# A change to a kernel

A Trainium2 kernel in raw Bass. Each change is traced through the code before it is run; then its result is given, and at the end why.

## The inputs

From the reference program:

~~~python
D_MODEL = 1024
BATCH = 1
SEQ = 1024
DEPTH = 2
DEC_BATCH = 8
DEC_SEQ = 4
PAST_LEN = 8192
PAGE_SIZE = 128
N_MIXERS = 2
BRANCH = D_MODEL
HEAD_DIM = 128
N_HEADS = BRANCH // HEAD_DIM
HEAD_DK = HEAD_DIM
HEAD_DV = HEAD_DIM
CONV_W = 3
HGRN_CHUNK = 64
N_CONV_LAYERS = (DEPTH + 1) // 2
N_HGRN_LAYERS = DEPTH // 2
RMS_EPS = 1e-6
LOG_F_FLOOR = -20.0
kernel_name = "hybrid_shortconv_hgrn2_decode_step"
_drawn_inputs = setup_inputs
def setup_inputs(seed: int = 0) -> dict:
    key = jax.random.key(seed)
    ks = jax.random.split(key, 11)
    E = BRANCH
    return {
        "x_prompt": jax.random.normal(ks[0], (BATCH, SEQ, D_MODEL), jnp.float32),
        "x_sample": jax.random.normal(ks[1], (DEC_BATCH, DEC_SEQ, D_MODEL), jnp.float32),
        "state_conv": jax.random.normal(ks[2], (N_CONV_LAYERS, DEC_BATCH, CONV_W - 1, E), jnp.float32),
        "state_hgrn": 0.5 * jax.random.normal(ks[3], (N_HGRN_LAYERS, DEC_BATCH, N_HEADS, HEAD_DK, HEAD_DV), jnp.float32),
        "norm_pre": 1.0 + 0.05 * jax.random.normal(ks[4], (DEPTH, D_MODEL), jnp.float32),
        "w_in": jax.random.normal(ks[5], (DEPTH, D_MODEL, 4 * E), jnp.float32) * D_MODEL ** -0.5,
        "conv_w": jax.random.normal(ks[6], (N_CONV_LAYERS, CONV_W, E), jnp.float32) * CONV_W ** -0.5,
        "hgrn_lb_logits": 0.5 * jax.random.normal(ks[7], (N_HGRN_LAYERS, E), jnp.float32),
        "hgrn_onorm": 1.0 + 0.05 * jax.random.normal(ks[8], (N_HGRN_LAYERS, HEAD_DV), jnp.float32),
        "w_out": jax.random.normal(ks[9], (DEPTH, E, D_MODEL), jnp.float32) * E ** -0.5,
        "norm_post": 1.0 + 0.05 * jax.random.normal(ks[10], (DEPTH, D_MODEL), jnp.float32),
    }
def setup_inputs(seed=0):
    import zlib
    import numpy as np
    out = dict(_drawn_inputs(seed))
    spreads = {}
    factors = {}
    for name, (base, spread) in spreads.items():
        noise = np.random.default_rng([zlib.crc32(name.encode()), seed]).standard_normal(out[name].shape)
        drawn = base * np.exp(spread * noise) if base else spread * noise
        out[name] = __import__('jax').numpy.asarray(drawn.astype(out[name].dtype))
    for name, factor in factors.items():
        out[name] = (out[name] * factor).astype(out[name].dtype)
    return out
~~~

## The kernel

This version passes the check below. Parts that the changes do not touch are left out, as marked.

~~~python
from contextlib import ExitStack
import concourse.bass as bass
from concourse import mybir
F32 = mybir.dt.float32
F32R = mybir.dt.float32r
U8 = mybir.dt.uint8
ALU = mybir.AluOpType
ACT = mybir.ActivationFunctionType
AX = mybir.AxisListType
P = 128
HP = P // 2
D = 1024
KT = D // P
NP = 1024
NB, NS = 8, 4
NSAMP = NB * NS
T = NP + NSAMP
CH = T // 3
# ... lines 19 to 28 left out
TT = CK + 1
# ... lines 30 to 32 left out
HT, QT = T // 2, T // 4
NQ = 4
KH = KT // 2
# ... lines 36 to 40 left out
class Events:
    def __init__(self, sem, names, last=None):
        self.sem, self.names = sem, list(names)
        self.index = {n: k for k, n in enumerate(self.names)}
        self.last = {n: k for k, n in enumerate(last)} if last else self.index
        self.cursor = 0
    def now(self, name):
        round_, k = divmod(self.cursor, len(self.names))
        index = self.last if round_ >= WRITTEN - 1 else self.index
        assert index[name] == k, (name, k)
        self.cursor += 1
        return self.sem
    def many(self, *names):
        for n in names:
            self.now(n)
        return self.sem, len(names)
    def at(self, round_, name):
        index = self.last if isinstance(round_, int) and round_ == KT - 1 else self.index
        return round_ * len(self.names) + index[name] + 1
def build(nc, x_prompt, x_sample, state_conv, state_hgrn, norm_pre, w_in, conv_w, lb_logits, onorm,
          w_out, norm_post, y_prompt, y_sample, conv_p, conv_s, hgrn_p, hgrn_s):
    ctx = ExitStack()
    with ctx:
        def sb(name, shape, dt=F32):
            return ctx.enter_context(nc.sbuf_tensor(name, shape, dt))
        def sem(name):
            return ctx.enter_context(nc.semaphore(name))
        REG = 2 * KT * T
        SLOT = 2 * KH * HT
        reg_a = sb("reg_a", [P, REG], F32R)
        reg_b_at = nc.sbuf_base
        reg_b = sb("reg_b", [P, REG], F32R)
        ARENA = 11800
        arena_at = nc.sbuf_base
        arena = sb("arena", [P, ARENA])
# ... lines 76 to 84 left out
        B_OP = {"m1": operand(reg_a, 0), "m2": operand(reg_a, 1), "m6": operand(reg_a, 2), "m7": operand(reg_a, 3),
                "m5": operand(reg_b, 0), "m4": operand(reg_b, 1), "m3": operand(reg_b, 2)}
        o_raw = nc.alloc_sbuf_tensor_at("o_raw", [P, KT * T], F32, offset=reg_b_at + 4 * 3 * SLOT)
        h_raw = o_raw[:, :].rearrange("p (k t) -> p k t", k=KT)
        def wout_tile(reg, m):
            if m < 2:
                return [wsplit[:, m, i].rearrange("p k c -> p (k c)") for i in range(2)]
            at = 2 * (m - 2) * D
            return [reg[:, at + i * D:at + (i + 1) * D] for i in range(2)]
        ident = sb("ident", [P, P])
        cst = sb("cst", [P, 65])
        PRE, POST, CW, LBL, ONRM = 0, 2 * KT, 4 * KT, 7 * KT, 8 * KT
# ... lines 97 to 101 left out
        bmask = sb("bmask", [P, NB])
        small = sb("small", [P, 48])
        class Plan:
            def __init__(self, at=0):
                self.at = at
            def take(self, n):
                self.at += n
                assert self.at <= ARENA, self.at
                return arena[:, self.at - n:self.at]
        pl = Plan(SLOT)
        c_st = pl.take(KT * 2 * NB)
        c_last = pl.take(KT * 18)
# ... lines 114 to 121 stand in the diff
        pl = Plan(WORK)
        UL = 2 + NP
        c_u = pl.take(UL + NB * (NS + 2))
        c_acc = pl.take(T)
        c_m1 = pl.take(HT)
        c_gate = pl.take(T)
        c_w = pl.take(3)
        c_s3 = pl.take(KH * P)
        RING = 3 * 2 * KH * P
        ring_at = ARENA - RING
        pl.take(ring_at - pl.at)
        ring = pl.take(RING)
        LAST_P = 2 * KT
        last_s, last_p = ring[:, 0:P], ring[0:LAST_P, P:2 * P]
        w_ring = nc.alloc_sbuf_tensor_at("w_ring", [P, RING], F32R, offset=arena_at + 4 * ring_at)
        def w_block(name):
            i = PRODUCTS.index(name)
            n = 2 * KH * P
# ... lines 140 to 143 left out
            v = v.rearrange("p (s k c) -> p s k c", s=2, k=KH)
            return [v[:, s] for s in range(2)]
        A11, A12, A21, A22 = wraw[:, 1, 0:KH], wraw[:, 1, KH:], wraw[:, 0, 0:KH], wraw[:, 0, KH:]
        S3 = c_s3.rearrange("p (k c) -> p k c", k=KH)
        A_RAW = {"m1": A11, "m2": A12, "m6": A11, "m7": S3, "m5": A21, "m4": A22, "m3": A12}
        pl = Plan()
# ... lines 150 to 174 left out
        def rows_at(at):
            return arena[:, at:at + D]
        o_x = [rows_at(i * D) for i in range(3)]
        o_n = [rows_at((3 + i) * D) for i in range(2)]
        o_t = rows_at(5 * D + 224 + T)
        o_g = rows_at(8 * T + 64)
        o_tr = [rows_at(8 * T + 64 + (1 + i) * D) for i in range(2)]
        assert 8 * T + 64 + 3 * D <= ARENA
        def raw_tile(ap):
            return ap.rearrange("p (k c) -> p k c", k=KT)
        out1_top = nc.alloc_sbuf_tensor_at("w_out1_raw", [P, 4 * D], F32, offset=reg_b_at + 4 * 3 * SLOT)
        OUT1_RAW = (wraw[:, 0], wraw[:, 1], *[raw_tile(out1_top[:, i * D:(i + 1) * D]) for i in range(4)],
                    raw_tile(rows_at(5 * D)), raw_tile(rows_at(5 * D + 224 + T + D)))
        TOP_A = 12 * D
        out2_top = nc.alloc_sbuf_tensor_at("w_out2_raw", [P, 4 * D + 2 * QD], F32, offset=reg_b_at - 4 * REG + 4 * TOP_A)
        OUT2_AGAIN = (*[raw_tile(out2_top[:, i * D:(i + 1) * D]) for i in range(4)], *[raw_tile(r) for r in o_tr],
                      wraw[:, 0], wraw[:, 1])
        smp_o = sb("smp_o", [P, KT * NSAMP])
        smp_x = (arena[:, 6 * D:6 * D + QD], out2_top[:, 4 * D:4 * D + QD])
        smp_g = (o_tr[1][:, 0:QD], out2_top[:, 4 * D + QD:])
        smp_h = o_tr[1][:, QD:2 * QD]
        smp_t, smp_n = r_tt[:, 0:QD], r_tt[:, QD:2 * QD]
        same_row = r_os
        def o_part(i, half):
            rows = (wraw[:, 0].rearrange("p k c -> p (k c)"), wraw[:, 1].rearrange("p k c -> p (k c)"), r_q, r_vr)[i]
# ... lines 200 to 207 stand in the diff
        proj_done = sem("proj_done")
        bank_free = [sem(f"bank_free{i}") for i in range(4)]
        pool_ev = Events(sem("pool_ev"), ["id0", "id"] + [f"m{m}{s}" for m in MASKED for s in "abc"]
# ... lines 211 to 220 stand in the diff
        eps_set = sem("eps_set")
        K_PE, K_DVE, K_ACT = sem("const_pe"), sem("const_dve"), sem("const_act")
        F_ACT = Events(sem("first_act"), [f"g{q}" for q in range(NQ)])
        F_DVE = Events(sem("first_dve"), ["st", "cw", "a0", "a1", "a2", "last", "o"])
        W_HI = Events(sem("block_hi"), PRODUCTS)
        W_LO = Events(sem("block_lo"), ["s3", "s1", "m1", "m2", "s2", "s4", "m6", "m7", "m5", "m4", "m3"])
        M_PE = Events(sem("block_product"), [f"{m}{q}" for m in PRODUCTS for q in range(2)])
        C_ACT = Events(sem("conv_act"), [f"{s}{side}{q}" for side in "ab" for s in ("m1", "u2", "m7") for q in range(2)]
                       + ["g1", "g0"])
        PAIR = [f"c{x}{{}}{q}" for x in ("11", "22", "21") for q in range(2)]
        C_DVE = Events(sem("conv_dve"), [n.format("a") for n in PAIR] + ["u0", "u10", "u11", "st", "cw", "a0", "a1", "a2", "last"]
                       + [n.format("b") for n in PAIR[0:2]] + ["acc0"] + [n.format("b") for n in PAIR[2:]])
        O_DVE = Events(sem("conv_out_dve"), ["acc10", "acc11", "oz", "o"])
# ... lines 234 to 236 left out
        A_PO = Events(sem("out_act"), ["s0", "s1", "sd1", "sq", "sd2"])
        V_PO = Events(sem("out_dve"), ["t0", "ms", "t1", "rs", "x1", "rs2", "xn"])
        P_TR = Events(sem("turn_pe"), ["ta", "tb"])
        V_TR = Events(sem("turn_dve"), ["ga", "gb", "lo"])
        A_TR = Events(sem("turn_act"), ["hi"])
        A_P2 = Events(sem("out2_act"), ["s0", "s1", "sd1"])
        V_P2 = Events(sem("out2_dve"), ["t0", "ms", "t1", "rs", "x"])
        first_half_x = sem("first_half_x")
        Q_PE = [Events(sem("sample_pe"), ["y", "n1", "n2", "tr"]), Events(sem("sample2_pe"), ["y", "n1"])]
        Q_ACT = [Events(sem("sample_act"), ["sq", "sd", "sq2", "sd2", "hi"]), Events(sem("sample2_act"), ["sq", "sd"])]
        Q_DVE = [Events(sem("sample_dve"), ["t", "rs", "x", "rs2", "xn", "g", "lo"]),
                 Events(sem("sample2_dve"), ["t", "rs", "x"])]
# ... lines 249 to 253 left out
        V_Y = Events(sem("out2_sum"), ["y0", "y1"])
        q_sig, z_sig = sem("q_sig"), sem("z_sig")
        PR = Events(sem("rec_pe"), ["vt", "kst", "dg", "L8", "os", "us", "L16", "L64", "L32", "kt", "u", "o0", "o1"],
# ... lines 257 to 259 left out
        VR = Events(sem("rec_dve"), GATED + ["u2", "w4", "u4", "qb", "k3c", "kl", "as", "w8", "u8", "w16", "u16", "am", "w32", "c8",
# ... lines 261 to 263 left out
        AR = Events(sem("rec_act"), ["gc", "vh", "vt", "sv", "kts", "qr", "kr", "os", "sqs", "q32", "k32", "kt", "sq0", "sq1", "sd"],
# ... lines 265 to 267 left out
        E_ACT = Events(sem("last_head_act"), ["fa", "k", "qc"])
# ... lines 269 to 291 left out
        OUT_RAW = (wraw[:, 0], wraw[:, 1], *[r[:, 0:D].rearrange("p (k c) -> p k c", k=KT) for r in (r_q, r_vr, r_f)],
                   wraw[:, 0], wraw[:, 1], r_q[:, 0:D].rearrange("p (k c) -> p k c", k=KT))
# ... lines 294 to 300 left out
        def store_sample(engine, q):
            cols, own = quarter(q)
            engine.dma_start(y_sample.rearrange("b s d -> (b s) d")[:, cols], smp_x[1][own, :]).then_inc(smp_out, 16)
        VALUE_BANK = 3
        FIRST = ((0, 0), (0, 1), (1, 0), (1, 1), (0, 2), (1, 2), (2, 0), (2, 1), (2, 2))
        block = ctx.enter_context(nc.Block())
        @block.sync
        def _(sp):
            def load_w(n, src, slot, half, guard=True):
                if guard:
                    sp.wait_ge(w_lo, n - 1)
                sp.dma_start(wraw[:, slot], src).then_inc(w_in_s[slot], 16)
# ... lines 313 to 333 stand in the diff
            def load_pair(n, side, first=False):
                p = 2 * n + side
                for slot, t in ((0, 1 + 2 * side), (1, 2 * side)):
                    src = wsrc(w_in[0], n * P + (P + COL0[t]))
                    if first:
                        sp.wait_ge(w_lo, 3 + slot)
                    else:
                        sp.wait_ge(W_LO.sem, W_LO.at(p - 1, ("m4", "m3")[slot]))
# ... lines 342 to 352 left out
            def load_x(i):
                if i >= 3:
                    sp.wait_ge(V_PO.sem, V_PO.at(i - 3, "xn"))
# ... lines 356 to 359 left out
            for k in range(KT):
                if k < 2:
                    sp.wait_ge(W_LO.sem, W_LO.at(LASTP, ("m4", "m3")[k]))
# ... lines 363 to 368 left out
            for q in range(4):
                cols, own = quarter(q)
                sp.dma_start(smp_x[0][own, :], sample_x_rows(x_sample)[:, cols]).then_inc(smp_x_in[0], 16)
                sp.dma_start(smp_g[0][own, :], norm_post[0:1, cols].broadcast_to([NSAMP, QD])).then_inc(smp_g_in[0], 16)
# ... lines 373 to 377 left out
            sp.dma_start(o_g, norm_post[0:1, :].broadcast_to([P, D])).then_inc(g_in, 16)
            QC, FC, VC, ZC = 0, D, 2 * D, 3 * D
            for i in range(CK):
                if i == 0:
# ... lines 382 to 387 left out
                    for q in range(4):
                        cols, own = quarter(q)
                        sp.dma_start(x1_dram[NP:T, cols], smp_x[0][own, :]).then_inc(smp_kept, 16)
# ... lines 391 to 401 left out
            for k in range(2):
                sp.wait_ge(w_lo, NW3 - 1 + k)
# ... lines 404 to 406 left out
            sp.wait_ge(w_lo, NW3 + 1)
# ... lines 408 to 413 left out
            for k in (6, 7):
                sp.wait_ge(w_lo, NW3 + k - 4)
# ... lines 416 to 418 left out
            for q in range(4):
                cols, own = quarter(q)
                sp.dma_start(smp_x[1][own, :], x1_dram[NP:T, cols]).then_inc(smp_x_in[1], 16)
                sp.dma_start(smp_g[1][own, :], norm_post[1:2, cols].broadcast_to([NSAMP, QD])).then_inc(smp_g_in[1], 16)
# ... lines 423 to 437 left out
            sp.dma_start(o_g, norm_post[1:2, :].broadcast_to([P, D])).then_inc(g_in, 16)
# ... lines 439 to 464 left out
        def _(pool):
            pool.memset(ident[:, :], 0.0).then_inc(pool_ev.now("id0"), 1)
# ... lines 467 to 480 left out
            for g in range(3):
# ... lines 482 to 484 left out
                pool.affine_select(out=own, in_=own, compare_op=ALU.is_ge, fill=0.0, base=0,
                                   pattern=[[-NS, NB]], channel_multiplier=1).then_inc(pool_ev.now(f"b{g}b"), 1)
                pool.wait_ge(pool_ev.sem, pool_ev.at(0, f"b{g}b"))
                pool.affine_select(out=own, in_=own, compare_op=ALU.is_ge, fill=0.0, base=NS - 1,
                                   pattern=[[NS, NB]], channel_multiplier=-1).then_inc(pool_ev.now(f"b{g}c"), 1)
# ... lines 490 to 504 left out
                    pool.wait_ge(ot_done, h)
                ones = arena[:, 0:2 * T].rearrange("p (g b n) -> p g b n", g=2, n=B8)[:, :, :, B4 - 1]
                pool.memset(ones, 1.0).then_inc(pool_one, 1)
                pool.wait_ge(VR.sem, VR.at(h, "kq"))
                pool.memset(r_am, 0.0).then_inc(am_zero, 1)
            for h in range(KT):
                set_places(h)
# ... lines 512 to 527 stand in the diff
                pe.wait_ge(S_DN.sem, S_DN.at(i, "xn"))
                if i >= 2:
                    pe.wait_ge(S_DT.sem, S_DT.at(i - 2, "tb"))
                for half in range(2):
# ... lines 532 to 538 stand in the diff
                for k in range(KT):
                    rhs = [s[:, k, c * CH:(c + 1) * CH] for s in src]
                    for i, (wi, hi) in enumerate(((0, 0), (1, 0), (0, 1))):
                        mm = nc.tensor.matmul(bank[b][:, 0:CH], w[wi][:, k, :], rhs[hi],
                                              start=(k == 0 and i == 0), stop=(k == KT - 1 and i == 2))
                mm.then_inc(proj_done, 1)
            def slot(i):
                return [wsplit[:, i, 0], wsplit[:, i, 1]]
            def first_group(g):
# ... lines 548 to 575 stand in the diff
                w = w_block(name)
                for q in range(2):
                    guards(q)
                    for k in range(KH):
                        for i, (wi, hi) in enumerate(((0, 0), (1, 0), (0, 1))):
                            mm = nc.tensor.matmul(bank[banks[q]][:, 0:QT], w[wi][:, k, :],
                                                  B_OP[name][hi][:, k, q * QT:(q + 1) * QT],
                                                  start=(start and k == 0 and i == 0),
                                                  stop=(k == KH - 1 and i == 2), skip_group_check=not start)
                    mm.then_inc(M_PE.now(f"{name}{q}"), 1)
            def pair_products(j, side, first=False):
# ... lines 587 to 589 left out
                def x_free(q):
# ... lines 591 to 595 left out
                    elif side == 0:
                        if q:
                            pe.wait_ge(bank_free[3], emptied(NQ))
                    else:
                        pe.wait_ge(bank_free[q], emptied(NQ))
                def y_free(q):
# ... lines 602 to 605 left out
                    else:
                        pe.wait_ge(bank_free[2], emptied(NQ))
# ... lines 608 to 616 left out
                block_product(p, "m6", X, False, lambda q: pe.wait_ge(C_ACT.sem, C_ACT.at(j - 1, f"m1{s}{q}")))
# ... lines 618 to 623 left out
                block_product(p, "m4", Z_BANKS, False, lambda q: pe.wait_ge(C_ACT.sem, C_ACT.at(j - 1, f"m7{s}{q}")))
                block_product(p, "m3", X, False, lambda q: pe.wait_ge(C_DVE.sem, C_DVE.at(j - 1, f"c22{s}{q}")))
# ... lines 626 to 632 left out
            nc.tensor.transpose(bank[6][:, 0:P], c_last[:, LAST_P:], ident[:, :]).then_inc(tail_pe, 1)
            nc.tensor.transpose(bank[7][0:LAST_P, 0:P], c_last[:, 0:LAST_P], ident[:, :]).then_inc(tail_pe, 1)
            o0 = planes(reg_a)
            def sample_products(layer, b, raws):
                for k in range(KT):
                    for q in range(4):
                        cols, own = quarter(q)
# ... lines 640 to 656 left out
            def turn_rows(i):
                r = rows_of(i)
                pe.wait_ge(V_PO.sem, V_PO.at(i, "xn"))
# ... lines 660 to 663 left out
                for half, name in enumerate(("ta", "tb")):
                    for k in range(4):
                        kk = half * 4 + k
# ... lines 667 to 677 left out
            for k in range(KT):
                pe.wait_ge(w_lo, NW1 + k + 1)
# ... lines 680 to 700 left out
            pe.wait_ge(Q_DVE[0].sem, Q_DVE[0].at(0, "xn"))
# ... lines 702 to 719 left out
            def level(h, m, b, keys_of=r_K, queries_of=r_Q, packed=None):
                b = bank[b]
                if m >= 32:
                    for c in range(CK):
                        rows, cols = slice(c % 2 * HP, (c % 2 + 1) * HP), slice(c * HP, (c + 1) * HP)
# ... lines 725 to 841 left out
            for n, (i, c) in enumerate(FIRST):
                pe.wait_ge(w_lo, NW2 + i + 1)
                if i == 0:
                    pe.wait_ge(V_TR.sem, V_TR.at((2, 5, 7)[c], "lo"))
                    if c == NCH - 1:
                        pe.wait_ge(Q_DVE[0].sem, Q_DVE[0].at(0, "lo"))
# ... lines 848 to 870 left out
            def high(k, which=(HH, LH)):
                pe.wait_ge(w_hi, NW3 + k + 1)
# ... lines 873 to 876 left out
                for n in range(NCH):
                    if k == 0:
                        pe.wait_ge(bank_free[n], emptied(bank_use(NW3)))
                    terms(n, k, which)
            def low(k, which=(HL,)):
                pe.wait_ge(w_lo, NW3 + k + 1)
# ... lines 883 to 937 left out
            for n, i in enumerate(ORDER2):
# ... lines 939 to 952 left out
                if n == 0:
                    pe.wait_ge(o_lo, KT)
                    pe.wait_ge(w_lo, NW3 + KT)
# ... lines 956 to 959 left out
            sample_norm(1, 2 * (SAMPLE2 % 4) + 1, 0, "n1", "sq")
        @block.scalar
        def _(act):
            A = nc.scalar.activation
            def split_hi(s, half, used, dst=None):
                act.wait_ge(w_in_s[s], (half + LOADED2) * 16)
                act.wait_ge(proj_done, used)
# ... lines 967 to 976 stand in the diff
                  scale=1.0 / D).then_inc(S_AN.now("sd"), 1)
            def first_hi(t):
                act.wait_ge(w_in_s[t % 2], 16 * (t // 2 + 1))
                if t >= 2:
# ... lines 981 to 991 stand in the diff
                b = (0, 2)[q % 2]
                a, e = q * QT, min((q + 1) * QT, NP)
                ins = A(c_u[:, 2 + a:2 + e], bank[b][:, 0:e - a], ACT.Copy)
                if q == NQ - 1:
                    ins = A(us[:, :, 2:], bank[b][:, e - a:QT].rearrange("p (b s) -> p b s", b=NB), ACT.Copy)
# ... lines 997 to 1018 stand in the diff
            def sums_hi(name, event, dst):
                act.wait_ge(T_DVE.sem, T_DVE.at(0, event))
                kk, tt = {"t1": (0, 0), "t3": (0, 1), "t2": (1, 1), "t4": (1, 0)}[event]
                if event == "t4":
                    act.wait_ge(proj_done, 4 * NQ)
                A(B_OP[dst][0], h_raw[:, kk * KH:(kk + 1) * KH, tt * HT:(tt + 1) * HT],
                  ACT.Copy).then_inc(T_ACT.now(name), 1)
            def block_hi(p, name, first=False):
                if name == "m1":
                    act.wait_ge(w_in_s[1], 16 * p + 48)
                elif name == "m4":
                    act.wait_ge(w_in_s[0], 16 * p + 48)
                elif name in ("m6", "m7", "m5", "m3"):
                    act.wait_ge(W_LO.sem, W_LO.at(p, {"m6": "s2", "m7": "s3", "m5": "s1", "m3": "s4"}[name]))
                if not first:
                    act.wait_ge(M_PE.sem, M_PE.at(p - 1, f"{name}1"))
                elif name in ("m1", "m2"):
                    act.wait_ge(proj_done, 3 * NQ)
                elif name in ("m6", "m7"):
                    act.wait_ge(proj_done, 4 * NQ)
                A(w_block(name)[0], A_RAW[name], ACT.Copy).then_inc(W_HI.now(name), 1)
            first_hi(2)
            sums_hi("h5", "t1", "m5")
            sums_hi("h7", "t3", "m7")
            first_hi(3)
            for name in ("m1", "m2"):
                block_hi(0, name, True)
            sums_hi("h6", "t2", "m6")
            for q in range(NQ):
                act.wait_ge(proj_done, 3 * NQ + q + 1)
                A(c_gate[:, q * QT:(q + 1) * QT], bank[J0_BANK[q]][:, 0:QT], ACT.Sigmoid).then_inc(F_ACT.now(f"g{q}"), 1)
            for name in PRODUCTS[2:]:
                block_hi(0, name, True)
            def move(j, what, s, banks, product, dst, guard):
                p = 2 * j - 2 + "ab".index(s)
                for q in range(2):
# ... lines 1055 to 1057 left out
                    A(dst[:, q * QT:(q + 1) * QT], bank[banks[q]][:, 0:QT], ACT.Copy).then_inc(C_ACT.now(f"{what}{s}{q}"), 1)
# ... lines 1059 to 1115 left out
            def conv_o_hi(k):
# ... lines 1117 to 1121 left out
                A(planes(reg_a)[0][:, k, 0:NP], o_raw[:, k * T:k * T + NP], ACT.Copy).then_inc(oc_hi, 1)
                if k % 4 == 3:
                    A(smp_o[:, (k - 3) * NSAMP:(k + 1) * NSAMP].rearrange("p (k s) -> p k s", k=4),
                      h_raw[:, k - 3:k + 1, NP:], ACT.Copy).then_inc(smp_in, 1)
            def out_hi(k):
# ... lines 1127 to 1131 left out
                A(wout_tile(reg_b, k)[0].rearrange("p (k c) -> p k c", k=KT), OUT1_RAW[k], ACT.Copy).then_inc(w_hi, 1)
# ... lines 1133 to 1162 left out
                    act.wait_ge(P_TR.sem, P_TR.at(i - 2, "tb"))
# ... lines 1164 to 1172 left out
            def evac(kind, c, done, h, b=None):
                act.wait_ge(proj_done, done)
                src = bank[c if b is None else b][:, 0:CH]
                cols = slice(c * CH, (c + 1) * CH)
# ... lines 1177 to 1265 left out
            def rec(h, s, last, final=False):
# ... lines 1267 to 1278 left out
                        act.wait_ge(V_TR.sem, V_TR.at(CK - 1, "lo"))
# ... lines 1280 to 1296 left out
                elif s == 5:
                    act.wait_ge(PR.sem, PR.at(h, "kst"))
                    at = 0 if final else 3 * P
                    A(kv_stk[0:STK, CK * P:], bank[7][0:STK, at:at + P], ACT.Copy).then_inc(AR.now("kts"), 1)
                    if not final:
                        act.wait_ge(VR.sem, VR.at(h, "w8"))
                        for dst, src, odd, name in ((r_Q, r_f, 0, "qr"), (r_K, r_kr, 1, "kr")):
                            A(halves(dst, 16, odd), halves(src, 16, odd), ACT.Copy).then_inc(AR.now(name), 1)
                elif s == 6:
                    act.wait_ge(PR.sem, PR.at(h, "os"))
                    A(r_os[:, :], bank[7][:, 0:P], ACT.Copy).then_inc(AR.now("os"), 1)
                    act.wait_ge(AR.sem, AR.at(h, "os"))
                    A(bank[7][:, P:2 * P], r_os[:, :], ACT.Square,
                      accum_out=small[:, CK:CK + 1]).then_inc(AR.now("sqs"), 1)
# ... lines 1311 to 1324 left out
                elif s == 10:
                    act.wait_ge(PR.sem, PR.at(h, "o1"))
                    for half in range(2):
                        A(r_sq[:, half * 512:(half + 1) * 512], bank[3 + half][:, :], ACT.Square).then_inc(AR.now(f"sq{half}"), 1)
                    act.wait_ge(VR.sem, VR.at(h, "r1"))
                    A(small[:, 16:17 + CK], small[:, 0:CK + 1], ACT.Sqrt, bias=eps[:, :], scale=1.0 / P).then_inc(AR.now("sd"), 1)
# ... lines 1331 to 1333 left out
            for n, (i, c) in enumerate(FIRST):
                if n == 6:
                    for k in range(3):
                        act.wait_ge(stored[k], 16 * SLOT_ROWS[k])
                    act.wait_ge(V_TR.sem, V_TR.at(CK - 1, "lo"))
# ... lines 1339 to 1354 left out
            def move_parts(first, last):
                for n in range(first, last):
                    act.wait_ge(part_done, n + 1)
                    A(o_part(n // 2, n % 2), bank[(0, 1, 2, 3, 0, 1, 2, 0)[n]][:, :], ACT.Copy).then_inc(part_moved, 1)
            def split_out(k):
                act.wait_ge(*OUT_LANDED[k])
                act.wait_ge(proj_done, G_OUT2 if k else G_OUT2 - 3)
                A(wout_tile(reg_a, k)[0].rearrange("p (k c) -> p k c", k=KT), OUT_RAW[k], ACT.Copy).then_inc(w_hi, 1)
            act.wait_ge(VR.sem, VR.at(KT - 1, "lb"))
            for c in range(NCH):
                act.wait_ge(bank_free[c], emptied(bank_use(NW2) + 3 + 4 * (KT - 1)))
# ... lines 1366 to 1368 left out
            A(r_Q, r_q, ACT.Copy).then_inc(E_ACT.now("qc"), 1)
# ... lines 1370 to 1385 left out
            act.wait_ge(w_lo, NW3 + KT)
# ... lines 1387 to 1416 left out
                store_sample(act, q)
        @block.vector
        def _(dve):
            V = nc.vector
            def split_lo(count, s, dst=None, hi=None):
                dve.wait_ge(w_hi, count)
                d, h = (wsplit[:, s, 1], wsplit[:, s, 0]) if dst is None else (dst, hi)
# ... lines 1424 to 1451 stand in the diff
                dve.wait_ge(proj_done, 2 * q + 2)
                dve.wait_ge(bank_free[2 * q % 4], emptied(2 * q // 4 + 1))
                b = J0_BANK[(2 * q + 1) % 4]
                a, e = q * QT, min((q + 1) * QT, NP)
                ins = V.tensor_tensor(c_u[:, 2 + a:2 + e], c_u[:, 2 + a:2 + e], bank[b][:, 0:e - a], ALU.mult)
                if q == NQ - 1:
                    ins = V.tensor_tensor(us[:, :, 2:], us[:, :, 2:], bank[b][:, e - a:QT].rearrange("p (b s) -> p b s", b=NB),
                                          ALU.mult)
                ins.then_inc(bank_free[(2 * q + 1) % 4], 1)
            def first_lo(t):
# ... lines 1462 to 1492 stand in the diff
                V.tensor_copy(masks[m][:, :], st_ms[:, 64 * i:64 * i + 64])
            V.tensor_copy(mask8[:, :], st_m8)
            V.tensor_copy(mask4[:, :], st_m4[0:NSAMP, :])
            V.memset(c_u[:, 0:2], 0.0)
            def taps(j, ev, round_):
                V.tensor_copy(us[:, :, 0:2], c_st[:, bass.ds(j * 2 * NB, 2 * NB)]
                              .rearrange("p (b w) -> p b w", b=NB)).then_inc(ev.now("st"), 1)
                for w in range(3):
                    ins = V.tensor_copy(c_w[:, w:w + 1], cst[:, bass.ds(j + CW + w * KT, 1)])
# ... lines 1502 to 1504 left out
                V.tensor_scalar(accs, us[:, :, 0:NS], c_w[:, 0:1], None, ALU.mult).then_inc(ev.now("a0"), 1)
                for w in (1, 2):
# ... lines 1507 to 1509 left out
                    V.scalar_tensor_tensor(accs, us[:, :, w:w + NS], c_w[:, w:w + 1], accs, ALU.mult,
                                           ALU.add).then_inc(ev.now(f"a{w}"), 1)
                V.tensor_copy(c_last[:, bass.ds(j * 2, 2)], c_u[:, NP:NP + 2])
                V.tensor_copy(c_last[:, bass.ds(j * 16 + LAST_P, 16)].rearrange("p (b w) -> p b w", b=NB),
                              us[:, :, NS:]).then_inc(ev.now("last"), 1)
            B11, B12 = h_raw[:, 0:KH, 0:HT], h_raw[:, 0:KH, HT:]
            B21, B22 = h_raw[:, KH:, 0:HT], h_raw[:, KH:, HT:]
            def sums_lo(name, hi_name, src, dst):
                dve.wait_ge(T_ACT.sem, T_ACT.at(0, hi_name))
                V.tensor_tensor(B_OP[dst][1], src, B_OP[dst][0].bitcast(F32), ALU.subtract).then_inc(T_DVE.now(name), 1)
            def block_sums(p, *names):
                for name in names:
# ... lines 1522 to 1528 left out
                    elif name == "s2":
                        dve.wait_ge(W_LO.sem, W_LO.at(p, "m2"))
# ... lines 1531 to 1535 left out
            def block_lo(p, *names):
                for name in names:
                    dve.wait_ge(W_HI.sem, W_HI.at(p, name))
                    hi, lo = w_block(name)
                    V.tensor_tensor(lo, A_RAW[name], hi.bitcast(F32), ALU.subtract).then_inc(W_LO.now(name), 1)
# ... lines 1541 to 1543 left out
            V.tensor_tensor(B11, B12, B11, ALU.subtract).then_inc(T_DVE.now("t1"), 1)
            dve.wait_ge(T_DVE.sem, T_DVE.at(0, "t1"))
            V.tensor_tensor(B12, B22, B12, ALU.subtract).then_inc(T_DVE.now("t3"), 1)
            for c in (1, 3):
                dve.wait_ge(bank_free[c], emptied(2))
# ... lines 1549 to 1551 left out
            for q in range(NQ):
                dve.wait_ge(proj_done, 2 * NQ + q + 1)
                cols = slice(q * QT, (q + 1) * QT)
                V.tensor_tensor(c_acc[:, cols], bank[J0_BANK[q]][:, 0:QT], c_acc[:, cols], ALU.mult).then_inc(bank_free[q], 1)
            dve.wait_ge(T_DVE.sem, T_DVE.at(0, "t3"))
            V.tensor_tensor(B22, B22, B11, ALU.subtract).then_inc(T_DVE.now("t2"), 1)
            def first_gate(q):
                dve.wait_ge(F_ACT.sem, F_ACT.at(0, f"g{q}"))
                cols = slice(q * QT, (q + 1) * QT)
                V.tensor_tensor(c_gate[:, cols], bank[J0_BANK[q]][:, 0:QT], c_gate[:, cols], ALU.mult).then_inc(bank_free[q], 1)
# ... lines 1562 to 1572 left out
            for q in range(NQ):
                dve.wait_ge(bank_free[q], emptied(NQ))
            dve.wait_ge(T_DVE.sem, T_DVE.at(0, "l5"))
            V.tensor_tensor(o_raw[:, 0:T], c_gate, c_acc, ALU.mult).then_inc(F_DVE.now("o"), 1)
            V.tensor_tensor(B21, B21, B22, ALU.subtract).then_inc(T_DVE.now("t4"), 1)
            block_lo(0, "m5", "m4", "m3")
            sums_lo("l4", "h4", B21, "m4")
            def combine(j, what, s, moved, product, banks, dst, src):
                p = 2 * j - 2 + "ab".index(s)
                for q in range(2):
                    dve.wait_ge(C_ACT.sem, C_ACT.at(j - 1, f"{moved}{s}{q}"))
                    dve.wait_ge(M_PE.sem, M_PE.at(p, f"{product}{q}"))
                    cols = slice(q * QT, (q + 1) * QT)
                    V.tensor_tensor(dst[:, cols], src[:, cols], bank[banks[q]][:, 0:QT],
                                    ALU.add).then_inc(C_DVE.now(f"{what}{s}{q}"), 1)
            def conv_o_lo(k):
                dve.wait_ge(oc_hi, k + 1)
                hi, lo = planes(reg_a)
                V.tensor_tensor(lo[:, k, 0:NP], o_raw[:, k * T:k * T + NP], hi[:, k, 0:NP].bitcast(F32),
                                ALU.subtract).then_inc(oc_lo, 1)
            def out_lo(k):
                hi, lo = [w.rearrange("p (k c) -> p k c", k=KT) for w in wout_tile(reg_b, k)]
                dve.wait_ge(w_hi, NW1 + k + 1)
                V.tensor_tensor(lo, OUT1_RAW[k], hi.bitcast(F32), ALU.subtract).then_inc(w_lo, 1)
            def last_half(j):
                for q in range(2):
                    dve.wait_ge(M_PE.sem, M_PE.at(2 * j - 1, f"m3{q}"))
                    cols = slice(HT + q * QT, HT + (q + 1) * QT)
# ... lines 1601 to 1699 left out
                    V.tensor_scalar(smp_n, smp_x[0], small[:, 46:47], None, ALU.mult).then_inc(ev.now("xn"), 1)
# ... lines 1701 to 1708 left out
                    dve.wait_ge(Q_ACT[0].sem, Q_ACT[0].at(0, "hi"))
# ... lines 1710 to 1733 left out
                    dve.wait_ge(A_TR.sem, A_TR.at(i - 2, "hi"))
                    dve.wait_ge(V_TR.sem, V_TR.at(i - 2, "lo"))
# ... lines 1736 to 1744 left out
                dve.wait_ge(A_TR.sem, A_TR.at(i, "hi"))
# ... lines 1746 to 1897 left out
            def out2_lo(k):
                hi, lo = [w.rearrange("p (k c) -> p k c", k=KT) for w in wout_tile(reg_a, k)]
                dve.wait_ge(w_hi, NW3 + k + 1)
                V.tensor_tensor(lo, OUT_RAW[k], hi.bitcast(F32), ALU.subtract).then_inc(w_lo, 1)
            def rec(h, s, last, final=False):
# ... lines 1903 to 1992 left out
                elif s == 9:
                    dve.wait_ge(PR.sem, PR.at(h, "u"))
                    dve.wait_ge(s0_out, h * 16 + 16)
                    for c in range(CK):
                        cols = slice(c * P, (c + 1) * P)
# ... lines 1998 to 2020 left out
            def evac(kind, c, j):
                sig, buf = (q_sig, r_q) if kind == "q" else (z_sig, r_g)
                cols = slice(c * CH, (c + 1) * CH)
# ... lines 2024 to 2090 left out
~~~

## The check

Each version is built for the chip and then run in the instruction-level simulator with its race detector on. The run must end, and the outputs must be finite and agree with the reference within bounds. A version can fail by a data race, a semaphore race, a deadlock, NaN or inf, wrong values, a read of memory that it has not written, or a refusal by the build. The simulator fills memory that was never written with NaN and refuses most reads of bytes that still belong to an earlier tile.

## Change 1, to the kernel above

~~~diff
--- before.py
+++ after.py
@@ -114,8 +114,8 @@
         WORK = pl.at
         st_row = pl.take(D)
         st_vec = pl.take(P)
-        st_x = [pl.take(D) for _ in range(3)]
-        st_n = [pl.take(D) for _ in range(2)]
+        first_x = nc.alloc_sbuf_tensor_at("first_x", [P, KT * D], F32, offset=reg_b_at - 4 * REG + 4 * 2 * SLOT)
+        st_x = [*[first_x[:, i * D:(i + 1) * D] for i in range(KT)], pl.take(D)]
         st_lb = pl.take(4 * KT).rearrange("p (a k) -> p a k", a=4)
         st_ms = pl.take(len(MASKED) * 64)
         st_m8, st_m4 = pl.take(P), pl.take(NSAMP)
@@ -200,8 +200,8 @@
             return rows[:, half * HALF:(half + 1) * HALF]
         bank = [ctx.enter_context(nc.psum_tensor(f"bank{i}", [P, 512], F32)) for i in range(8)]
         x1_dram = nc.dram_tensor("x1_scratch", (T, D), F32, kind="Internal").ap()
-        x_in = [sem(f"x_in{i}") for i in range(3)]
-        vec_in, cst_in = sem("vec_in"), sem("cst_in")
+        x_in = [sem(f"x_in{i}") for i in range(TT)]
+        pre_in, vec_in, cst_in = sem("norm_pre_in"), sem("vec_in"), sem("cst_in")
         w_in_s = [sem(f"w_loaded{i}") for i in range(2)]
         w_hi, w_lo = sem("w_hi"), sem("w_lo")
         out_in_q, out_in_v, out_in_f = sem("w_out_in_q"), sem("w_out_in_v"), sem("w_out_in_f")
@@ -211,10 +211,10 @@
                          + [f"b{g}{s}" for g in range(3) for s in "abc"]
                          + ["d0", "d1", "d2", "e0", "e1", "e2", "qb0", "as0"])
         S_AN = Events(sem("start_act_norm"), ["sq", "sd"])
-        S_AT = Events(sem("start_act_split"), ["hi"])
+        S_AT = Events(sem("start_act_split"), ["hi0", "hi1"])
         S_DN = Events(sem("start_dve_norm"), ["rs", "xn"])
         S_DT = Events(sem("start_dve_split"), ["ta", "tb"])
-        S_LO = Events(sem("start_dve_lo"), ["lo"])
+        S_LO = Events(sem("start_dve_lo"), ["lo0", "lo1"])
         T_DVE = Events(sem("sums_dve"), ["t1", "t3", "t2", "l7", "l6", "l5", "t4", "l4"])
         T_ACT = Events(sem("sums_act"), ["h5", "h7", "h6", "h4"])
         S_PE = Events(sem("start_pe"), ["ta", "tb"])
@@ -313,21 +313,21 @@
             def load_input(i):
                 r = rows_of(i)
                 src = x_prompt[0, i * P:(i + 1) * P, :] if i < 8 else x_sample.rearrange("b s d -> (b s) d")
-                sp.dma_start(st_x[i % 3][0:r, :], src).then_inc(x_in[i % 3], 16)
-            load_input(0)
-            for src, row, n in ((norm_pre, PRE, 2), (norm_post, POST, 2), (conv_w[0], CW, 3), (lb_logits, LBL, 1)):
-                sp.dma_start(st_vec[row:row + n * KT, :], src.rearrange("l (k p) -> (l k) p", p=P)).then_inc(vec_in, 16)
-            sp.dma_start(st_vec[ONRM:ONRM + 1, :], onorm).then_inc(vec_in, 16)
-            sp.dma_start(st_row[0:2 * NB, :], state_conv[0].rearrange("b w c -> (b w) c")).then_inc(cst_in, 16)
-            for i in range(9):
-                if i >= 3:
-                    sp.wait_ge(S_DN.sem, S_DN.at(i - 3, "xn"))
-                if i:
-                    load_input(i)
-                if i == 3:
+                sp.dma_start(st_x[i][0:r, :], src).then_inc(x_in[i], 16)
+            def load_vector(src, row, n, done):
+                sp.dma_start(st_vec[row:row + n * KT, :], src.rearrange("l (k p) -> (l k) p", p=P)).then_inc(done, 16)
+            for i in range(TT):
+                load_input(i)
+                if i == 0:
+                    load_vector(norm_pre, PRE, 2, pre_in)
+                if i == 2:
                     load_w(0, wsrc(w_in[0], 0), 0, 0, False)
                 if i == 4:
                     load_w(1, wsrc(w_in[0], 2 * D), 1, 0, False)
+            for src, row, n in ((norm_post, POST, 2), (conv_w[0], CW, 3), (lb_logits, LBL, 1)):
+                load_vector(src, row, n, vec_in)
+            sp.dma_start(st_vec[ONRM:ONRM + 1, :], onorm).then_inc(vec_in, 16)
+            sp.dma_start(st_row[0:2 * NB, :], state_conv[0].rearrange("b w c -> (b w) c")).then_inc(cst_in, 16)
             COL0 = (0, 2 * D, D, 3 * D)
             for t in (2, 3):
                 load_w(t, wsrc(w_in[0], COL0[t]), t % 2, 1)
@@ -512,16 +512,17 @@
         @block.tensor
         def _(pe):
             pe.wait_ge(pool_ev.sem, pool_ev.at(0, "id"))
-            pe.wait_ge(vec_in, 5 * 16)
-            nc.tensor.transpose(bank[7][:, 0:65], st_vec[0:65, :], ident[0:65, 0:65]).then_inc(K_PE, 1)
-            pe.wait_ge(cst_in, 16)
-            for k in range(KT):
-                mm = nc.tensor.transpose(bank[6][:, k * 16:(k + 1) * 16], st_row[0:16, k * P:(k + 1) * P],
-                                         ident[0:16, 0:16])
-                if k < NQ:
-                    mm.then_inc(bank_free[k], 1)
-            mm.then_inc(K_PE, 1)
-            pe.wait_ge(K_DVE, 2)
+            pe.wait_ge(pre_in, 16)
+            nc.tensor.transpose(bank[7][:, 0:2 * KT], st_vec[0:2 * KT, :], ident[0:2 * KT, 0:2 * KT]).then_inc(K_PE, 1)
+            def turn_constants():
+                pe.wait_ge(vec_in, 4 * 16)
+                pe.wait_ge(cst_in, 16)
+                pe.wait_ge(S_DT.sem, S_DT.at(7, "tb"))
+                nc.tensor.transpose(bank[6][:, 0:65], st_vec[0:65, :], ident[0:65, 0:65])
+                for k in range(KT):
+                    mm = nc.tensor.transpose(bank[6][:, P + k * 16:P + (k + 1) * 16], st_row[0:16, k * P:(k + 1) * P],
+                                             ident[0:16, 0:16])
+                mm.then_inc(K_PE, 1)
             pairs = ((3, 4), (5, 6))
             def turn_input(i):
                 r = rows_of(i)
@@ -532,7 +533,9 @@
                     for k in range(4):
                         kk = half * 4 + k
                         mm = nc.tensor.transpose(bank[pairs[i % 2][half]][:, k * P:k * P + r],
-                                                 st_n[i % 2][0:r, kk * P:(kk + 1) * P], ident[0:r, 0:r])
+                                                 st_x[i][0:r, kk * P:(kk + 1) * P], ident[0:r, 0:r])
+                        if i == 0 and k < 2:
+                            mm.then_inc(bank_free[2 * half + k], 1)
                     mm.then_inc(S_PE.now("ta" if half == 0 else "tb"), 1)
             def group(b, w, src, c, use):
                 pe.wait_ge(bank_free[c], emptied(use))
@@ -548,28 +551,36 @@
                 t, q = (g % 2, g // 2) if g < 2 * NQ else (g // NQ, g % NQ)
                 b = J0_BANK[g % 4]
                 pe.wait_ge(bank_free[g % 4], emptied(g // 4))
-                pe.wait_ge(w_lo, t + 1)
-                pe.wait_ge(S_LO.sem, S_LO.at(q, "lo"))
+                pe.wait_ge(w_hi, t + 1)
                 w = slot(t % 2)
                 cols = slice(q % 2 * QT, (q % 2 + 1) * QT)
-                for k in range(KT):
-                    src = B_OP[(("m1", "m4"), ("m2", "m3"))[k // KH][q // 2]]
-                    for i, (wi, hi) in enumerate(((0, 0), (1, 0), (0, 1))):
+                for i, (wi, hi) in enumerate(((0, 0), (1, 0), (0, 1))):
+                    for k in range(KT):
+                        if i == 0 and k % KH == 0:
+                            pe.wait_ge(S_AT.sem, S_AT.at(q, f"hi{k // KH}"))
+                        elif i == 1 and k == 0:
+                            pe.wait_ge(w_lo, t + 1)
+                        elif i == 2 and k % KH == 0:
+                            pe.wait_ge(S_LO.sem, S_LO.at(q, f"lo{k // KH}"))
+                        src = B_OP[(("m1", "m4"), ("m2", "m3"))[k // KH][q // 2]]
                         mm = nc.tensor.matmul(bank[b][:, 0:QT], w[wi][:, k, :], src[hi][:, k % KH, cols],
                                               start=(k == 0 and i == 0), stop=(k == KT - 1 and i == 2))
                 mm.then_inc(proj_done, 1)
             def keep_busy(n):
                 for k in range(n):
                     nc.tensor.transpose(bank[0][:, 0:P], ident[:, :], ident[:, :])
-            BETWEEN = {2: 12, 3: 8, 4: 8}
-            START = {4: 0, 5: 1, 6: 2, 7: 3, 8: 4}
+            START = {3: (0,), 4: (1,), 6: (2, 3), 7: (4,)}
             for i in range(TT):
                 turn_input(i)
-                if i in BETWEEN:
-                    keep_busy(BETWEEN[i])
-                if i in START:
-                    first_group(START[i])
+                if i == 2:
+                    keep_busy(6)
+                for g in START.get(i, ()):
+                    if g == 3:
+                        pe.wait_ge(K_DVE, 1)
+                    first_group(g)
             for g in range(5, 4 * NQ):
+                if g == 6:
+                    turn_constants()
                 first_group(g)
             def block_product(p, name, banks, start, guards):
                 pe.wait_ge(W_LO.sem, W_LO.at(p, name))
@@ -967,10 +978,10 @@
                 A(wsplit[:, s, 0] if dst is None else dst, wraw[:, s], ACT.Copy).then_inc(w_hi, 1)
             def normalise(i):
                 r = P if i < 8 else NSAMP
-                act.wait_ge(x_in[i % 3], 16 * (i // 3 + 1))
+                act.wait_ge(x_in[i], 16)
                 if i:
                     act.wait_ge(S_AN.sem, S_AN.at(i - 1, "sq"))
-                A(reg_b[0:r, 0:D], st_x[i % 3][0:r, :], ACT.Square,
+                A(reg_b[0:r, 0:D], st_x[i][0:r, :], ACT.Square,
                   accum_out=small[0:r, i:i + 1]).then_inc(S_AN.now("sq"), 1)
                 act.wait_ge(S_AN.sem, S_AN.at(i, "sq"))
                 A(small[0:r, 16 + i:17 + i], small[0:r, i:i + 1], ACT.Sqrt, bias=eps[0:r, :],
@@ -981,11 +992,10 @@
                     act.wait_ge(proj_done, 2 * NQ - 1 + t % 2)
                 A(wsplit[:, t % 2, 0], wraw[:, t % 2], ACT.Copy).then_inc(w_hi, 1)
             def token_hi(q):
-                act.wait_ge(S_DT.sem, S_DT.at((2, 4, 6, 8)[q], "tb"))
                 for kk in range(2):
-                    ins = A(B_OP[(("m1", "m4"), ("m2", "m3"))[kk][q // 2]][0][:, :, q % 2 * QT:(q % 2 + 1) * QT],
-                            h_raw[:, kk * KH:(kk + 1) * KH, q * QT:(q + 1) * QT], ACT.Copy)
-                ins.then_inc(S_AT.now("hi"), 1)
+                    act.wait_ge(S_DT.sem, S_DT.at((2, 4, 6, 8)[q], ("ta", "tb")[kk]))
+                    A(B_OP[(("m1", "m4"), ("m2", "m3"))[kk][q // 2]][0][:, :, q % 2 * QT:(q % 2 + 1) * QT],
+                      h_raw[:, kk * KH:(kk + 1) * KH, q * QT:(q + 1) * QT], ACT.Copy).then_inc(S_AT.now(f"hi{kk}"), 1)
             us = c_u[:, UL:].rearrange("p (b s) -> p b s", b=NB)
             def first_v(q):
                 act.wait_ge(proj_done, 2 * q + 1)
@@ -997,22 +1007,22 @@
                 ins.then_inc(bank_free[b], 1)
             act.wait_ge(eps_set, 1)
             A(small[:, 47:48], eps[:, :], ACT.Sqrt)
-            normalise(0)
-            normalise(1)
-            for i in range(9):
-                if i + 2 < TT:
-                    normalise(i + 2)
-                if i == 1:
-                    first_hi(0)
-                if i == 3:
-                    first_hi(1)
-                if i in (2, 4, 6, 8):
-                    token_hi(i // 2 - 1)
-                if i == 6:
-                    first_v(0)
-                if i == 8:
-                    first_v(1)
-            act.wait_ge(K_DVE, 3)
+            for i in range(3):
+                normalise(i)
+            first_hi(0)
+            normalise(3)
+            token_hi(0)
+            first_hi(1)
+            for i in (4, 5, 6):
+                normalise(i)
+            first_v(0)
+            token_hi(1)
+            normalise(7)
+            normalise(8)
+            token_hi(2)
+            first_v(1)
+            token_hi(3)
+            act.wait_ge(K_DVE, 4)
             A(st_lb[:, 1], st_lb[:, 0], ACT.Exp).then_inc(K_ACT, 1)
             first_v(2)
             first_v(3)
@@ -1424,28 +1434,27 @@
                 V.tensor_tensor(d, wraw[:, s], h.bitcast(F32), ALU.subtract).then_inc(w_lo, 1)
             V.memset(eps[:, :], EPS).then_inc(eps_set, 1)
             dve.wait_ge(K_PE, 1)
-            V.tensor_copy(cst[:, :], bank[7][:, 0:65]).then_inc(K_DVE, 1)
-            dve.wait_ge(K_PE, 2)
-            V.tensor_copy(c_st, bank[6][:, 0:KT * 16]).then_inc(K_DVE, 1)
-            dve.wait_ge(K_DVE, 2)
-            V.tensor_tensor(st_lb[:, 0], cst[:, LBL:LBL + KT], cst[:, LBL:LBL + KT], ALU.subtract).then_inc(K_DVE, 1)
+            V.tensor_copy(cst[:, 0:2 * KT], bank[7][:, 0:2 * KT]).then_inc(K_DVE, 1)
+            def constants():
+                dve.wait_ge(K_PE, 2)
+                V.tensor_copy(cst[:, 2 * KT:], bank[6][:, 2 * KT:65]).then_inc(K_DVE, 1)
+                V.tensor_copy(c_st, bank[6][:, P:P + KT * 16]).then_inc(K_DVE, 1)
+                dve.wait_ge(K_DVE, 2)
+                V.tensor_tensor(st_lb[:, 0], cst[:, LBL:LBL + KT], cst[:, LBL:LBL + KT], ALU.subtract).then_inc(K_DVE, 1)
             def normalise(i):
                 r = P if i < 8 else NSAMP
                 dve.wait_ge(S_AN.sem, S_AN.at(i, "sd"))
                 V.reciprocal(small[0:r, 32 + i:33 + i], small[0:r, 16 + i:17 + i]).then_inc(S_DN.now("rs"), 1)
                 dve.wait_ge(S_DN.sem, S_DN.at(i, "rs"))
-                if i >= 2:
-                    dve.wait_ge(S_PE.sem, S_PE.at(i - 2, "tb"))
-                V.tensor_scalar(st_n[i % 2][0:r, :], st_x[i % 3][0:r, :], small[0:r, 32 + i:33 + i], None,
+                V.tensor_scalar(st_x[i][0:r, :], st_x[i][0:r, :], small[0:r, 32 + i:33 + i], None,
                                 ALU.mult).then_inc(S_DN.now("xn"), 1)
             def token_lo(q):
-                dve.wait_ge(S_AT.sem, S_AT.at(q, "hi"))
                 cols = slice(q % 2 * QT, (q % 2 + 1) * QT)
                 for kk in range(2):
+                    dve.wait_ge(S_AT.sem, S_AT.at(q, f"hi{kk}"))
                     op = B_OP[(("m1", "m4"), ("m2", "m3"))[kk][q // 2]]
-                    ins = V.tensor_tensor(op[1][:, :, cols], h_raw[:, kk * KH:(kk + 1) * KH, q * QT:(q + 1) * QT],
-                                          op[0][:, :, cols].bitcast(F32), ALU.subtract)
-                ins.then_inc(S_LO.now("lo"), 1)
+                    V.tensor_tensor(op[1][:, :, cols], h_raw[:, kk * KH:(kk + 1) * KH, q * QT:(q + 1) * QT],
+                                    op[0][:, :, cols].bitcast(F32), ALU.subtract).then_inc(S_LO.now(f"lo{kk}"), 1)
             us = c_u[:, UL:].rearrange("p (b s) -> p b s", b=NB)
             accs = c_acc[:, NP:].rearrange("p (b s) -> p b s", b=NB)
             def first_u(q):
@@ -1462,31 +1471,48 @@
                 dve.wait_ge(w_hi, t + 1)
                 V.tensor_tensor(wsplit[:, t % 2, 1], wraw[:, t % 2], wsplit[:, t % 2, 0].bitcast(F32),
                                 ALU.subtract).then_inc(w_lo, 1)
-            normalise(0)
-            for i in range(9):
+            def scale_turned(i):
                 r = P if i < 8 else NSAMP
-                if i < 8:
-                    normalise(i + 1)
                 for half, name in enumerate(("ta", "tb")):
                     dve.wait_ge(S_PE.sem, S_PE.at(i, name))
                     src = bank[((3, 4), (5, 6))[i % 2][half]][:, :].rearrange("p (k t) -> p k t", k=4)[:, :, 0:r]
                     g = cst[:, PRE + 4 * half:PRE + 4 * half + 4].unsqueeze(2).broadcast_to([P, 4, r])
                     V.tensor_tensor(h_raw[:, 4 * half:4 * half + 4, i * P:i * P + r], src, g, ALU.mult).then_inc(S_DT.now(name), 1)
-                if i in (2, 4):
-                    first_lo(i // 2 - 1)
-                if i in (3, 5, 7):
-                    token_lo(i // 2 - 1)
-                if i == 8:
-                    first_u(0)
+            normalise(0)
+            normalise(1)
+            dve.wait_ge(K_DVE, 1)
+            scale_turned(0)
+            normalise(2)
+            scale_turned(1)
+            scale_turned(2)
+            normalise(3)
+            first_lo(0)
+            token_lo(0)
+            normalise(4)
+            first_lo(1)
+            scale_turned(3)
+            normalise(5)
+            scale_turned(4)
+            normalise(6)
+            token_lo(1)
+            scale_turned(5)
+            scale_turned(6)
+            normalise(7)
+            normalise(8)
+            first_u(0)
+            token_lo(2)
+            scale_turned(7)
+            scale_turned(8)
+            first_u(1)
             token_lo(3)
-            first_u(1)
+            constants()
             dve.wait_ge(K_ACT, 1)
             V.reciprocal(st_lb[:, 2], st_lb[:, 1]).then_inc(K_DVE, 1)
-            dve.wait_ge(K_DVE, 4)
+            dve.wait_ge(K_DVE, 5)
             V.tensor_tensor(st_lb[:, 3], st_lb[:, 1], st_lb[:, 2], ALU.mult).then_inc(K_DVE, 1)
-            dve.wait_ge(K_DVE, 5)
+            dve.wait_ge(K_DVE, 6)
             V.tensor_tensor(lb[:, 0], st_lb[:, 3], st_lb[:, 3], ALU.subtract).then_inc(K_DVE, 1)
-            dve.wait_ge(K_DVE, 6)
+            dve.wait_ge(K_DVE, 7)
             V.tensor_scalar(lb[:, 1], lb[:, 0], -1.0, 1.0, ALU.mult, ALU.add).then_inc(K_DVE, 1)
             dve.wait_ge(pool_ev.sem, pool_ev.at(0, "as0"))
             for i, m in enumerate(MASKED):
~~~

### Trace

1. The hunks in order.
   - Staging: `st_x` becomes eight tiles in `first_x` (reg_a from 2*SLOT) plus one arena tile. `st_n` goes, and `st_row` and `st_vec` stay first after `WORK`.
   - Semaphores: one `x_in` per tile, new `pre_in`, and `S_AT`/`S_LO` become two-event.
   - SP: all nine inputs load at once. `norm_pre` loads early, and the other vectors and `state_conv` load last.
   - PE: a small transpose goes to bank 7. `turn_constants` (bank 6) runs before group 6. Initial `bank_free` increments move into `turn_input(0)`. Group terms are reordered and `START` is new.
   - ACT: `normalise`, `token_hi` and the schedule change, with `K_DVE` 4.
   - DVE: split `constants()`, in-place scaling, new schedule, and `K_DVE` 5, 6, 7.

2. Space of `first_x`. T = 1056, HT = 528, KH = 4, so SLOT = 2*4*528 = 4224 and REG = 16896 = 4 slots. `first_x` takes 8*1024 = 8192 of the 8448 elements in slots 2 and 3 of reg_a, which hold m6 and m7. Could the m7 or m6 operands overwrite inputs still being turned? `sums_hi("h7", "t3", "m7")` waits on t3, which DVE issues after `scale_turned(8)`, and that waits on `S_PE` tb of tile 8. All turns are complete, so this closes. Token operands m1 and m2 use slots 0 and 1 of reg_a, and the Square dump uses reg_b slot 0. Neither meets `first_x`.

3. In-place scaling. DVE writes `st_x[i]` after `S_AN.at(i, "sd")`, which follows ACT's `sq` read. PE reads after `xn`. Each tile is loaded once on its own semaphore, 16. It closes.

4. Initial `bank_free`. Tile 0, half 0, k = 0, 1 increments banks 0 and 1, and half 1 increments 2 and 3. That is one increment each, as in the removed loop, and none lands on the k = 3 transpose that carries `S_PE`.

5. Is there a cycle in the new schedule? PE runs turns 0..3, group 0, turn 4, group 1, turns 5 and 6, groups 2 and 3, turn 7, group 4, turn 8, group 5, constants.
   - Group 0 needs lo of q = 0 and w_lo 1. DVE issues `first_lo(0)` and `token_lo(0)` after `scale_turned(2)`, while ACT's `first_hi(0)` needs only its weight load and `token_hi(0)` only S_DT 2.
   - Turn 4 needs xn 4, the next DVE step. ACT's `first_v(0)` needs group 0, after normalise 6, so DVE's normalise 6 is fed.
   - Group 4 needs lo of q = 2. ACT's `token_hi(2)` needs S_DT 6, and turn 6 precedes it.
   - `turn_constants` needs S_DT 7, and DVE reaches it without needing K_PE 2. Groups 6 and 7 need lo of q = 3, issued before `constants()`.
   
   No cycle shows.

6. Constants counters. K_DVE goes 1 (cst head), 2 (cst tail), 3 (c_st), 4 (st_lb 0), 5, 6, 7, 8. ACT's wait for 4 and DVE's waits for 5, 6 and 7 each name the producer. PE also waits for 1 before group 3, and DVE for 1 before `scale_turned(0)` and for 2 in `constants()`; other waits on this semaphore, if any, are in left-out lines. `vec_in` gets three vector loads plus onorm, 4*16 = 64, and rows 0..15 come by `pre_in`. The 65 columns and the 128 columns at P fit bank 6. The wait for S_DT 7 tb covers the last reader of bank 6 from the turns.

7. Who else owns the bytes of `st_row` now that its read comes late? `WORK = pl.at` is followed by `st_row = pl.take(D)`, so `st_row` is arena columns WORK..WORK+1023. The next plan is `pl = Plan(WORK)`, whose first take is `c_u = pl.take(UL + NB * (NS + 2))`, 1026 + 48 = 1074 columns. So `c_u` is WORK..WORK+1073 and covers all of `st_row`. The state rows lie on partitions 0..15, and `c_u` is written on all 128.

8. Writers of `c_u`. `first_v(q)` on ACT waits for `proj_done` 2q + 1 and writes `c_u[:, 2 + a:2 + e]`. For q = 0 that is columns 2..265, after group 0. For q = 1 it is 266..529, after group 2. `first_u(q)` on DVE multiplies the same columns in place after `proj_done` 2q + 2.
   The old code read `st_row` before any group. It waited on `cst_in`, turned the rows, then waited on `K_DVE` 2. The new code turns them only after group 5.

9. Is the read ordered against `first_v(0)`? Group 4 waits `bank_free[0]` for `emptied(1)`, whose increment comes from `first_v(0)`. So ACT has overwritten columns 2..265 of partitions 0..15 before PE's transposes read `st_row`. If the DMA landed earlier, `c_st` receives V projections in place of the state.

10. Is the DMA ordered against that write? SP issues `sp.dma_start(st_row[0:2 * NB, :], ...)` after the vector loads, with no wait before it. ACT's `first_v(0)` waits only for `proj_done`. No group before `turn_constants` waits on `cst_in`, since PE first does that inside it. The DMA write and ACT's write share partitions 0..15, columns 2..265, with no semaphore between them. The Trainium skill's DMA page says the full completion semaphore is what tells that data has landed, and ACT has no such wait, direct or transitive.

11. The q = 1 columns. `first_v(1)` needs `proj_done` 3, so it can run from group 2 on. PE's transposes k = 2, 3, 4 read `st_row` columns 256..639, which include 266..529. PE's waits directly before them are `vec_in`, `cst_in` and S_DT 7 tb, behind the waits of its earlier turns and groups. `first_u(1)` comes on DVE after `scale_turned(8)`, later than S_DT 7, so its in-place write of 266..529 is concurrent with PE's read. Nothing PE does before its read waits for `first_u(1)`, and `first_u(1)` does not wait for K_PE 2. This is a second unordered pair.

12. Neighbouring overlaps. `st_vec` is WORK+1024..1151, and `c_u` columns 1024..1073 and `c_acc` from 1074 lie over it. They are written in the last quarter or later, q = 3, whose `proj_done` 7 follows `turn_constants` on PE, so they close. `st_x[8]` at 1152..2175 meets `c_acc` and the start of `c_m1`, whose writes follow the turns. The faults are confined to `st_row`.

13. Weighing. The corrupted state of step 9 would give finite wrong values if the run were let through. The overlapping accesses of steps 10 and 11 have no ordering edge on any schedule, and the race detector meets them during the opening phase, before outputs are compared. No build refusal or cycle was found. The forecast is a data race on the bytes shared by `st_row` and `c_u`.

Verdict before the run: it fails with a data race (chance of passing: 4 in 100).

### Result

The version failed with a data race.

~~~text
RaceCondition: Single-core race (core 0)
WRITE(arena) without proper synchronization with prior op WRITE(arena) that updates cst_in to 16, but this WRITE only waited on cst_in >= 0. The prior op is SDMA packets on HWDGE queue of SP (qSPDynamicHW) engines 0,1,2,3,4,5,6,7,8,9,10,11,12,13,14,15 (#16 on engine 0).
Prior Instruction I-75 :  SP DMACopy out=[dt.float32@arena_set+4496:[[11800, 16], [1, 1024]]] in=[dt.float32@in_state_conv_set:[[1024, 16], [1, 1024]]] queue=qSPDynamicHW mode=Copy oob_is_err=True cce_op=AluOpType.bypass single_packet=False ant_dge_precooked=True  update:S[cst_in]+=16
Current Instruction I-4376 : ACT Activation wait:S[proj_done]>=1 out=[dt.float32@arena_set+4498:[[11800, 128], [1, 264]]] in=[dt.float32@bank0_set:[[512, 128], [1, 264]], 0, 1, 0] func=ActivationFunctionType.Copy  update:S[bank_free0]++1
~~~

## Trying a fix

Step 10 found it: I-75 is the `state_conv` load into `st_row` at 4496 = `WORK`, and I-4376 is `first_v(0)` writing 264 columns from 4498, `c_u` column 2, after `proj_done` 1. Moving `st_row` clear of `c_u` cures steps 9 and 11 as well.

~~~diff
--- before.py
+++ after.py
@@ -113,5 +113,5 @@
         c_last = pl.take(KT * 18)
         WORK = pl.at
-        st_row = pl.take(D)
+        pl.take(D)
         st_vec = pl.take(P)
         first_x = nc.alloc_sbuf_tensor_at("first_x", [P, KT * D], F32, offset=reg_b_at - 4 * REG + 4 * 2 * SLOT)
@@ -120,4 +120,5 @@
         st_ms = pl.take(len(MASKED) * 64)
         st_m8, st_m4 = pl.take(P), pl.take(NSAMP)
+        st_row = pl.take(D)
         pl = Plan(WORK)
         UL = 2 + NP
~~~

The hole keeps every other staging tile in place, and `st_row` now lies over columns of `c_gate`. Printed ACT writers there follow `K_DVE` 4, which follows `K_PE` 2; DVE writers follow `constants()`. The staging ends far below `ARENA`. No count changes. The remaining risk is a left-out wait on `K_DVE` or `x_in` with an old number, or another fault hidden behind this race; passing is likelier. Chance of passing: 76 in 100.

The patched version passed the check.

By the printed takes `st_row` now starts past the end of `c_u` and of `c_acc`, and the check found no other race; the patched version was not run on a chip. Which later tiles `st_row` lies over depends on the length of `MASKED`, which stands in a left-out line: with fewer than five entries it would also meet the end of `c_m1`. It also settles the forecast's doubt about left-out waits on `K_DVE` and `x_in`, for this check only. The patch cures the fault without adding order, and the constants still turn late. It leaves the first 1024 columns from `WORK` without a staging tile.

## Why change 1 failed

A staging tile may share bytes with a later plan's tile only while every later-plan write to the shared bytes comes after both the landing of the load and the last read of the staged data. Previously PE waited for `cst_in` 16 and `K_DVE` 2 before any turn or group, so `proj_done` carried that order to ACT.

A chip would be harmed (not run). A late DMA overwrites projections; an early one loses state.

The trace in hindsight. Steps 7 to 10 decided it, and what they rest on holds: the shared start at `WORK`, the 1074-column `c_u`, and no `cst_in` wait ahead of `first_v(0)`. Step 9 is wrong in one detail: group 5 waits for the increment of `bank_free[1]` by `first_u(0)`, so PE would read the V projections already multiplied in place, not the projections themselves. The message names step 10's pair. The second fault, in step 11, is not named by the message, and no run showed it alone. The patched version lacks it, since `st_row` shares no columns with `c_u`. Step 9's loss of the state is not run. Step 6 left other waits on `K_DVE` to left-out lines, and the pass of the patched version settles that doubt for the check only.

To carry over. When a load's first consumer is moved later in a kernel that reuses one arena through several plans, recompute the staging tile's columns in the later plan and check that each writer there still inherits both the load's completion wait and the end of its last read.
